# A change to a kernel

A Trainium2 kernel in raw Bass. Each change is traced through the code before it is run; then its result is given, and at the end why.

## The inputs

From the reference program:

~~~python
D_MODEL = 1024
BATCH = 1
SEQ = 1024
DEPTH = 1
EPS = 1e-6
POOL_WINDOWS = (2, 4, 8, 16)
POOL_GROUP = D_MODEL // 8
POOL_WIDTH = len(POOL_WINDOWS) * POOL_GROUP
DIL_PAIRS = ((128, 1), (512, 4), (2048, 16))
DIL_HEADS_PER_GROUP = 4
DIL_HEADS = len(DIL_PAIRS) * DIL_HEADS_PER_GROUP
DIL_HEAD_DIM = 64
DIL_QKV_WIDTH = DIL_HEADS * DIL_HEAD_DIM
DIL_OUT_WIDTH = DIL_HEADS_PER_GROUP * DIL_HEAD_DIM
REL_BUCKETS = 32
REL_MAX_DIST = 2048
SB_HEADS = 4
SB_HEAD_DIM = 128
SB_WIDTH = SB_HEADS * SB_HEAD_DIM
SB_BLOCK = 128
S5_WIDTH = D_MODEL // 2
S5_CH = 16
S5_GROUPS = S5_WIDTH // S5_CH
S5_STATE = 64
FFN_HIDDEN = ((8 * D_MODEL + 3 * 256 - 1) // (3 * 256)) * 256
N_BRANCHES = 4
IN_WIDTH = POOL_WIDTH + 3 * DIL_QKV_WIDTH + 3 * SB_WIDTH + S5_WIDTH
BRANCH_WIDTHS = (POOL_WIDTH, DIL_OUT_WIDTH, SB_WIDTH, S5_WIDTH)
BRANCH_WIDTH = sum(BRANCH_WIDTHS)
DN_HEAD_DIM = 128
DN_WIDTH = D_MODEL // 2
DN_HEADS = DN_WIDTH // DN_HEAD_DIM
SHORT_CONV = 4
GLA_VAL_DIM = 128
def setup_inputs(seed=0):
    out = dict(first_inputs(seed))
    for name, value in second_inputs(seed + 1).items():
        if name != "x":
            out[name + "_2"] = value
    return out
def setup_inputs(seed=0):
    import zlib
    import numpy as np
    out = dict(_drawn_inputs(seed))
    spreads = {}
    factors = {'pool_scale': 3.018,
     's5_a_re': 200.0,
     's5_a_im': 62.72,
     's5_log_dt': 64.0,
     's5_b_re': 64.0,
     's5_b_im': 64.0,
     's5_c_re': 64.0,
     's5_c_im': 64.0,
     'ffn_norm_g': 2.955}
    for name, (base, spread) in spreads.items():
        noise = np.random.default_rng([zlib.crc32(name.encode()), seed]).standard_normal(out[name].shape)
        drawn = base * np.exp(spread * noise) if base else spread * noise
        out[name] = jnp.asarray(drawn.astype(out[name].dtype))
    for name, factor in factors.items():
        out[name] = (out[name] * factor).astype(out[name].dtype)
    return out
~~~

## The kernel

This version passes the check below. Parts that the changes do not touch are left out, as marked.

~~~python
import math
import numpy as np
import concourse.bass as bass
from concourse import mybir
from concourse.alu_op_type import AluOpType as ALU
F32 = mybir.dt.float32
F32R = mybir.dt.float32r
I32 = mybir.dt.int32
ACT = mybir.ActivationFunctionType
AXX = mybir.AxisListType.X
T = 1024
NEG = -1.0e30
# ... lines 13 to 34 left out
def shape_constants():
    c = {}
    i = np.arange(128)
    c["ident"] = np.eye(128, dtype=np.float32)
# ... lines 39 to 42 left out
    lev = -((i[:, None] % 2 == 1) & (i[None, :] == i[:, None] - 1)).astype(np.float32)
    c["lev"] = np.concatenate([lev] + [(i[:, None] >> l == i[None, :] >> l).astype(np.float32) for l in range(1, 7)], 1)
# ... lines 45 to 48 left out
    for g, w in enumerate((2, 4, 8, 16)):
# ... lines 50 to 53 left out
    for g, d in enumerate(DILS):
# ... lines 55 to 140 left out
TB = 4 * T
SHARED = {
    "parts_hi": "xn_hi gx_hi ys5_hi yp_hi yd_hi ysb_hi mx_hi hn_hi f1_hi ln0_hi ox_hi ln1_hi f2_hi",
    "parts_lo": "xn_lo gx_lo ys5_lo yp_lo yd_lo ysb_lo mx_lo hn_lo f1_lo ln0_lo ox_lo ln1_lo f2_lo",
    "pe_sums": "x_ss f1_ss rfin_ss ln0_s ln0_ss ln1_s ln1_ss ln2_s ln2_ss ln2_total gn_ss unit_ss ada_mm bias_mm pool_mm G_mm",
    "pe_turned": "s5_ut s5_wt s5_yt yd_t dil_vT sb_vT abt_t tok kt_t gl_kT",
# ... lines 147 to 154 stand in the diff
    "ln_x": "ln0_x ln1_x ln2_x",
    "ln_dve": "ln0_c ln1_c ln2_c ln0_mu ln1_mu ln2_mu ln2_rest ln2_sum ln2_d ln2_var ln0_w ln0_add ln1_add ln2_add",
    "ln_m": "ln0_m ln1_m",
    "sums_x": "x2 f1_x x1 f2_x",
# ... lines 159 to 168 left out
    "sb_pe": "sb_s sb_e sb_o",
    "sb_act": "sb_q0 sb_q sb_v sb_l sb_hi sb_w sb_ones",
    "sb_dve": "sb_sp sb_acc sb_z sb_vt sb_k sb_mo",
    "proj_act": "sm raw2 conv_silu z_out v_raw gqk put",
# ... lines 173 to 179 stand in the diff
    "gla_pe": "gl_g gl_at gl_s gl_o",
    "gla_act": "gl_a gl_l gl_e gl_kdt gl_oc",
    "gla_dve": "gl_d gl_kd gl_att gl_S gl_z gn_z gn_d",
}
# ... lines 184 to 198 left out
    def give(self, kind, *which):
        return self.count(kind, which, 1)
# ... lines 201 to 205 left out
    def then_inc(self, *a):
        return self
    def activation(self, *a, **k):
        return self
# ... lines 210 to 225 left out
    def scalar_tensor_tensor(self, *a, **k):
        return self
    def tensor_copy(self, *a, **k):
        return self
    def tensor_reduce(self, *a, **k):
        return self
    def tensor_scalar(self, *a, **k):
        return self
    def tensor_tensor(self, *a, **k):
        return self
    def tensor_tensor_scan(self, *a, **k):
        return self
    def transpose(self, *a, **k):
        return self
# ... lines 240 to 242 left out
    def wait_ge(self, kind, *which):
        if (kind, which) == (self.own, (0,)):
            return
        name, value = self.signals.at(kind, which)
        if value > self.past.get(name, 0):
            self.e.wait_ge(self.signals.sems[name], value)
            self.past[name] = value
    def step(self):
        self.n += 1
        return self.signals.give(self.own, self.n)
# ... lines 253 to 273 left out
def build(nc, A, out, scr, spill, bsc, hid):
    from contextlib import ExitStack
    ctx = ExitStack()
    with ctx:
        sig = Signals(lambda kind: ctx.enter_context(nc.semaphore(kind)))
        give, land = sig.give, sig.land
        named = [0]
        def mem(name, addr, shape, dt=F32):
            named[0] += 1
            h = nc.alloc_sbuf_tensor_at(f"{name}_{named[0]}", list(shape), dt, offset=addr)
            return h[tuple(slice(None) for _ in shape)]
        def tile(name, addr, dt=F32):
            return mem(name, addr, [128, T], dt)
# ... lines 287 to 293 left out
        ident = mem("ident", base + 1728, [128, 128])
# ... lines 295 to 297 left out
        ones = mem("ones", base + 2752, [128, 128])
# ... lines 299 to 358 left out
        def half_steps(pe, i, ps, xs, hf, order=None, done=True, signal=None):
            s, kt = place(i), PLAN[i][3]
            pe.wait_ge("w_lo", i)
            for at, k in enumerate(order or range(kt)):
                hi, lo, ready = xs[k]
                pe.wait_ge(*ready[hf])
                for n, (w, x) in enumerate(((whis, hi), (whis, lo), (wlos, hi))):
# ... lines 366 to 369 left out
        def product_steps(pe, ring, name, ft, xs, *until, k0=0, order=None):
# ... lines 371 to 376 left out
            for at, k in enumerate(order or range(kt)):
                hi, lo, ready = xs[k]
                pe.wait_ge(*ready)
                for n, (w, x) in enumerate(((whis, hi), (whis, lo), (wlos, hi))):
# ... lines 381 to 389 left out
        def sum_over_partitions(pe, ps, x, first, last, *signal):
            for h in range(2):
                ins = pe.e.matmul(ps[:, h * 512:(h + 1) * 512], ones, x[:, h * 512:(h + 1) * 512], start=first, stop=last)
            if signal:
                ins.then_inc(*give(*signal))
        def transposed(pe, ps, src, n, *signal):
            for j in range(n):
                ins = pe.e.transpose(ps[:, j * 128:(j + 1) * 128], src[:, j * 128:(j + 1) * 128], ident)
            ins.then_inc(*give(*signal))
        def inverse_root(act, dst, src, n, signal, tables=True):
# ... lines 400 to 402 left out
            act.e.activation(dst, src, ACT.Ln, scale=1.0 / n, bias=epsc).then_inc(*give(signal[0] + "_ln", *signal[1:]))
            act.wait_ge(signal[0] + "_ln", *signal[1:])
            act.e.activation(dst, dst, ACT.Exp, scale=-0.5).then_inc(*give(*signal))
# ... lines 406 to 422 left out
        def input_sp(sp):
# ... lines 424 to 435 left out
            sp.e.dma_start(ident, A["c_ident"]).then_inc(*land("c_ident"))
# ... lines 437 to 442 left out
        def input_pe(pe):
            total = psum.take(pe, [2], "x_ss", ("xn_rstd_ln", 1))
            pe.wait_ge("c_ones")
            for k in range(8):
                pe.wait_ge("x_sq", k, 0)
                pe.e.matmul(total[:, half[0]], ones, xtmp[k % 3][:, half[0]], start=(k == 0), stop=(k == 7)).then_inc(*give("x_ss", k, 0))
# ... lines 449 to 451 left out
            for k in range(8):
                next(steps[0])
                next(steps[1])
                if 3 <= k < 7:
                    pe.wait_ge("x_add", k - 3)
                    pe.e.matmul(total[:, half[1]], ones, squared[2 * k - 6], start=(k == 3), stop=(k == 6)).then_inc(*give("x_ss", k - 3, 1))
            pe.wait_ge("c_hot")
            pe.wait_ge("c_relb")
            rows = psum.take(pe, [3], "bias", ("bias_row", 1))
# ... lines 461 to 495 left out
        def input_dve(dve):
            dve.e.memset(ones, 1.0).then_inc(*give("c_ones"))
# ... lines 498 to 520 left out
            for g in range(3):
                dve.wait_ge("bias_mm", g)
                dve.wait_ge("c_pen")
                rows = psum.of("bias")[0:4, 512 * g:512 * g + 384] if g < 2 else psum.of("bias2")[0:4, 0:384]
# ... lines 525 to 628 left out
        def s5_coefficients(dve):
# ... lines 630 to 635 left out
            for m in (1, 2, 4):
                a, o = slice(1, m + 1), slice(m + 1, 2 * m + 1)
                bro = lambda x: x[:, m:m + 1, :].to_broadcast([128, m, 16])
# ... lines 639 to 649 left out
            b3 = lambda x: x.unsqueeze(2).to_broadcast([128, 16, 16])
# ... lines 651 to 678 left out
        for hf in range(2):
            turned = [(f"ut{hf}{fl}{x}", 1) for fl in range(2) for x in range(2)]
            SLOTS += turned + [(f"wt{hf}{n}", 1) for n in range(2)] if hf else [(f"wt{hf}{n}", 1) for n in range(2)] + turned
            SLOTS += [(f"turn{hf}", 7), (f"sin{hf}", 7), (f"rot{hf}", 7)]
            SLOTS += [(f"y{hf}{fl}", 1) for fl in range(2)]
# ... lines 684 to 695 left out
        def beside_pe(pe):
            def stream():
                for p, (name, ft) in enumerate(BESIDE):
# ... lines 699 to 752 left out
        def s5_pe(pe):
# ... lines 754 to 757 left out
            for hf in range(2):
                pk = [psum.take(pe, (pA, pB)[gl], f"s5k{hf}{gl}", ("s5_ks", hf, gl)) for gl in range(2)]
                pe.wait_ge("s5_cl", hf)
                for n in range(8):
                    i = 8 * hf + n
                    for gl in range(2):
                        rows = slice(64 * gl, 64 * gl + 64)
                        for m, (w, x) in enumerate(((Br, CL[0]), (Bi, CL[1]))):
                            ins = pe.e.matmul(pk[gl][0:16, 128 * n:128 * n + 128], w[rows, i, :],
# ... lines 767 to 769 left out
            for hf in range(2):
                def turned_inputs():
                    for fl in range(2):
                        f = 2 * hf + fl
                        dst = work[3 + fl]
# ... lines 775 to 777 left out
                        for q in range(8):
                            ins = pe.e.transpose(ps[:, 128 * q:128 * q + 128], U[:, f, q::8], ident)
                        ins.then_inc(*give("s5_ut", f, 0))
                        beside(f"ut{hf}{fl}0")
# ... lines 782 to 784 left out
                        beside(f"ut{hf}{fl}1")
# ... lines 786 to 794 left out
                for n in range(2):
                    pe.wait_ge("s5_wT", hf, n)
                    for q in range(8):
                        for gl in range(2):
                            ins = pe.e.matmul(pbu[n][64 * gl:64 * gl + 64, 128 * q:128 * q + 128], WT[n][:, q, 64 * gl:64 * gl + 64],
                                              Ug[:, 2 * q + gl, :], start=True, stop=True)
# ... lines 801 to 803 left out
                for fl in range(2):
                    f = 2 * hf + fl
                    ps = psum.take(pe, (pA, pB)[fl], f"s5y{f}", ("s5_yc", f, 1))
                    pe.wait_ge("s5_h", hf, 1)
                    for j in range(4):
                        for gl in range(2):
                            rows = slice(64 * gl, 64 * gl + 64)
                            n = 4 * fl + j
# ... lines 812 to 826 left out
        def s5_act(act):
# ... lines 828 to 835 left out
            for hf in range(2):
                for gl in range(2):
                    act.wait_ge("s5_kmm", hf)
                    g = slice(16 * hf + gl, 16 * hf + 16, 2)
                    act.e.copy(Ks[:, g, :], psum.of(f"s5k{hf}{gl}")[0:16, :].rearrange("p (a b) -> p a b", a=8)).then_inc(*give("s5_ks", hf, gl))
# ... lines 841 to 846 left out
            for hf in range(2):
                def turned_inputs():
                    for fl in range(2):
# ... lines 850 to 857 left out
                        act.e.copy(Ug[:, 8 * fl:8 * fl + 8, :], v8(psum.of(f"s5ut{f}1"))).then_inc(*give("s5_ug", f))
# ... lines 859 to 872 left out
                for fl in range(2):
                    f = 2 * hf + fl
                    act.wait_ge("s5_h", hf, 1)
                    for gl in range(2):
                        act.wait_ge("s5_y", f)
                        act.e.copy(work[fl].rearrange("p (t j g c) -> p g t j c", t=8, j=4, g=2)[:, gl, :, :, :],
                                   psum.of(f"s5y{f}").rearrange("p (g j t c) -> p g t j c", g=2, j=4, t=8)[:, gl, :, :, :]).then_inc(*give("s5_yc", f, gl))
# ... lines 880 to 1341 left out
        def dil_pe(pe):
# ... lines 1343 to 1358 left out
            def values(g, blk):
# ... lines 1360 to 1363 left out
                for h in range(4):
                    pe.wait_ge("dil_e", u, h)
                    for k in range(W // 128):
                        c0 = 256 - W + 128 * k
# ... lines 1368 to 1465 left out
        def dil_dve(dve):
# ... lines 1467 to 1471 left out
            def scores(g, blk):
# ... lines 1473 to 1485 left out
                if g == 2:
                    dve.wait_ge("c_blk")
                    dve.e.tensor_tensor(S[:, :, cs], S[:, :, cs], blkm.unsqueeze(1).to_broadcast([128, 4, 128]), ALU.add).then_inc(*dve.step())
# ... lines 1489 to 1562 left out
        def combine_act(act):
            i = begin_act(act, "w_in", 22)
            for g in range(3):
                act.wait_ge("comb_e", g)
                act.e.activation(dE[:, g, :, :], dE[:, g, :, :], ACT.Exp).then_inc(*give("comb_x", g))
# ... lines 1568 to 1578 left out
        def combine_dve(dve, beside):
# ... lines 1580 to 1597 left out
            for g in range(3):
# ... lines 1599 to 1602 left out
                for h in range(4):
                    v = dR[:, g, :, 64 * h:64 * h + 64]
                    dve.e.tensor_tensor(v, v, dE[:, g, :, HN_[h]:HN_[h] + 1].to_broadcast([128, 8, 64]), ALU.mult).then_inc(*dve.step())
# ... lines 1606 to 1714 left out
        def sb_act(act):
            def scores(u):
# ... lines 1717 to 1723 left out
                act.e.activation(t1[:, cs], t1[:, cs], ACT.Exp, scale=-1.0).then_inc(*act.step())
                act.wait_ge(*act.last)
                act.e.activation(t1[:, cs], t1[:, cs], ACT.Ln, bias=1.0).then_inc(*give("sb_l", n))
# ... lines 1727 to 1731 left out
            def weights(u):
# ... lines 1733 to 1735 left out
                if u["first"]:
                    act.wait_ge(*last_e)
                    act.e.activation(t1[:, cs], z[:, cs], ACT.Exp).then_inc(*give("sb_w", n))
                else:
                    act.wait_ge("sb_z", n)
                    act.e.activation(t1[:, cs], t1[:, cs], ACT.Exp).then_inc(*give("sb_w", n))
# ... lines 1742 to 2395 left out
        def tap(act, v, i):
# ... lines 2397 to 2399 left out
            act.e.activation(GCB[v], GSG[v][:, FPAD:], ACT.Identity, scale=vec("fconv", 88 + ft), bias=vec("fconv_b", ft)).then_inc(*give("f2_tap", v, i))
        def ffn2_act(act):
            _, _, ga, ba = COMB[1]
# ... lines 2403 to 2408 left out
            for n, (i, v) in enumerate(plain):
# ... lines 2410 to 2445 left out
            for c, k0, n in PARTS:
                for ft in range(16 if c == LAST else 8):
                    if ft < 8:
                        begin_act(act, "w_down2", ft, k0)
                    if c == 0:
# ... lines 2451 to 2458 left out
                        act.e.activation(X1[:, ft, :], X1[:, ft, :], ACT.Identity, scale=ga[:, ft:ft + 1], bias=ba[:, ft:ft + 1]).then_inc(*give("res", ft))
# ... lines 2460 to 2463 left out
        def ffn2_dve(dve):
# ... lines 2465 to 2482 left out
            for n, (i, v) in enumerate(plain):
# ... lines 2484 to 2541 left out
        COMB = [[comb[:, 32 * n + 8 * j:32 * n + 8 * j + 8] for j in range(4)] for n in range(2)]
# ... lines 2543 to 2551 left out
        def comb_dve(dve):
            for n, (g, o, sc, sh) in enumerate((("ln0_g", "ln0_b", sc_a, sh_a), ("ln1_g", "ln1_b", sc_f, sh_f))):
                gs, bs, ga, ba = COMB[n]
# ... lines 2555 to 2560 left out
                dve.e.tensor_scalar(ba, vec(o, 0, 8), ALPHA, None, ALU.mult).then_inc(*give("cmb", n))
        def ln_sum_pe(pe, ln, hf, total, ready):
            ps = bank.take(pe, [6], f"{ln}_s{hf}", (f"{ln}_mu", hf))
            pe.wait_ge(*ready, hf)
            pe.e.matmul(ps, ones, total[:, half[hf]], start=True, stop=True).then_inc(*give(f"{ln}_s", hf))
        def ln_square(ln, k, hf):
            return ltmp[int(ln[2])][k % 4][:, half[hf if hf else k // 4]]
        def ln_square_pe(pe, ln, k, hf):
# ... lines 2569 to 2571 left out
            pe.e.matmul(bank.of(f"{ln}_ss{hf}"), ones, ln_square(ln, k, hf), start=(k == 0), stop=(k == 7)).then_inc(*give(f"{ln}_ss", k, hf))
        def ln_total_pe(pe, ln):
            ps = bank.take(pe, [7], f"{ln}_ss0", (f"{ln}_root_ln", 0))
            pe.wait_ge(f"{ln}_add", 7)
            pe.e.matmul(ps, ones, ln_square(ln, 0, 0), start=True, stop=True).then_inc(*give(f"{ln}_ss", 7, 0))
# ... lines 2577 to 2606 left out
        def ln_last_act(act, ln, k, hf, X):
            x = X[:, k, half[hf]]
            act.wait_ge(f"{ln}_x", k, hf)
            if ln == "ln2":
                act.e.activation(x, x, ACT.Identity, scale=vec("ln2_g", k), bias=vec("ln2_b", k)).then_inc(*give("xo", k, hf))
# ... lines 2612 to 2615 left out
            act.e.activation(modulated(k, hf), x, ACT.Identity, scale=gs[:, k:k + 1], bias=bs[:, k:k + 1]).then_inc(*give(f"{ln}_m", k, hf))
# ... lines 2617 to 2648 left out
        def ln0_sum_pe(pe, hf):
            ps = bank.take(pe, [7], f"ln0_s{hf}", ("ln0_mu", hf))
            pe.wait_ge("t1_sum", 7, hf)
            pe.e.matmul(ps, ones, tail_sum[hf], start=True, stop=True).then_inc(*give("ln0_s", hf))
        def ln0_rfin_pe(pe, hf):
            ps = bank.take(pe, [6], f"rfin{hf}", ("rfin_ln", hf))
            pe.wait_ge("t1_add", 7, hf)
            pe.e.matmul(ps, ones, tail_sq[:, half[hf]], start=True, stop=True).then_inc(*give("rfin_ss", hf))
        ln0_squares = L0[0][0:4] + between[9:13]
        def ln0_total_pe(pe):
            ps = bank.take(pe, [7], "ln0_ss0", ("ln0_w", 0))
            pe.wait_ge("ln0_add", 7)
            pe.e.matmul(ps, ones, ln0_squares[0], start=True, stop=True).then_inc(*give("ln0_ss", 7, 0))
# ... lines 2662 to 2665 left out
        def ln0_square_pe(pe, k, hf):
# ... lines 2667 to 2669 left out
            pe.e.matmul(bank.of(f"ln0_ss{hf}"), ones, L0[hf][k % 4], start=(k == 0), stop=(k == 7)).then_inc(*give("ln0_ss", k, hf))
# ... lines 2671 to 2683 left out
        def ln0_last_act(act, k, hf):
            gs, bs = COMB[0][0:2]
            t = L0[hf][k % 4]
            act.wait_ge("cmb", 0)
# ... lines 2688 to 2690 left out
            act.e.activation(t, X2[:, k, half[hf]], ACT.Identity, scale=gs[:, k:k + 1], bias=bs[:, k:k + 1]).then_inc(*give("ln0_m", k, hf))
# ... lines 2692 to 2779 left out
        m_addr = heap
        upper = mem("upper", y_at + 2 * TB, [128, 128])
        mS = mem("mS", y_at + 8704, [128, 128])
        mT = mem("mT", y_at + 9216, [128, 128])
# ... lines 2784 to 2793 stand in the diff
        wk = [tile("wk", wk_at + n * TB) for n in range(4)]
        VT = [mem("VT", heap + n * TB, [128, 8, 128]) for n in range(4)]
        O0 = PLAN.index(("w_o", 0, 0, 8))
        at_heap, at_ft, at_g, at_a = (lambda n: heap + n * TB), (lambda n: ft_at + n * TB), (lambda n: ft_at + (8 + n) * TB), y_at + TB
# ... lines 2798 to 2807 left out
        WK_AT = {u[0:2]: n for n, u in enumerate(WK_USES)}
# ... lines 2809 to 2814 left out
        def proj_dst(ft):
            h = ft % 4
            return FT[h][0] if ft < 4 else FT[h][1] if ft < 8 else work_tile("v", ft)
# ... lines 2818 to 2835 left out
        ST1_IN = {start + G_STEPS.index("st1"): hp for hp, start in enumerate(G_FROM)}
# ... lines 2837 to 2845 left out
        def gla_pe(pe, hp, step):
# ... lines 2847 to 2854 left out
            def states(c0, n, ring):
                ps = psum.take(pe, ring, f"gls{hp}{c0}", ("gl_S", hp, c0 + n - 1, 1))
                pe.wait_ge("gl_kdt", hp)
                pe.wait_ge("vt", 21 + 2 * hp)
                for c in range(c0, c0 + n):
                    r = slice(64 * (c % 2), 64 * (c % 2) + 64)
                    x = 512 * (c % 2) + 256 * ((c - c0) // 2)
                    ins = pe.e.matmul(ps[:, x:x + 256], kdt[hp][r, c // 2, :], vt[r, c // 2, :], start=True, stop=True)
                ins.then_inc(*give("gl_s", hp, c0))
            def outputs():
                pos = [psum.take(pe, ring, f"glo{hp}{hh}", ("gl_oc", hp, hh)) for hh, ring in enumerate(([3], dense))]
# ... lines 2866 to 2899 left out
            elif step == "root":
                for hh, ring in enumerate(([3], dense)):
# ... lines 2902 to 2905 left out
        def gla_act(act, hp, step):
            b, tA, tB = gb_[hp], gA[hp], gB[hp]
            if step == "gate":
# ... lines 2909 to 2912 left out
                act.e.activation(tA, psum.of(f"glg{hp}"), ACT.Identity, bias=vec("gla_bg", hp)).then_inc(*give("gl_a", hp))
# ... lines 2914 to 2916 left out
                act.e.activation(tB, tB, ACT.Exp, scale=-1.0).then_inc(*act.step())
                act.wait_ge(*act.last)
                act.e.activation(tB, tB, ACT.Ln, bias=1.0).then_inc(*give("gl_l", hp))
            elif step == "exp":
                act.e.preload_act_table_set("natural_log_exp_and_others")
                act.wait_ge("gl_d", hp)
                act.e.activation(tB, tB, ACT.Exp).then_inc(*give("gl_e", hp, 0))
                act.e.activation(tA, b, ACT.Exp).then_inc(*give("gl_e", hp, 1))
                act.wait_ge("gl_e", hp, 1)
                act.e.activation(b, b, ACT.Exp, scale=-1.0).then_inc(*give("gl_e", hp, 2))
                act.e.activation(gel[hp], gbl[hp], ACT.Exp).then_inc(*give("gl_e", hp, 3))
# ... lines 2928 to 2953 left out
        def gla_dve(dve, hp, step):
            b, tA, tB, bl = gb_[hp], gA[hp], gB[hp], gbl[hp]
            q, k, S = GQ[hp], GK[hp], GS[hp]
            def masked(hh):
                dve.wait_ge("gl_at", hp, hh)
                dve.wait_ge("c_mG")
                dve.e.tensor_tensor(gat[hp][:, hh, :, :], psum.of(f"gla{hp}{hh}").rearrange("p (a b) -> p a b", a=8),
                                    mG.unsqueeze(1).to_broadcast([128, 8, 128]), ALU.mult).then_inc(*give("gl_att", hp, hh))
            def states(c0, n):
                for c in range(c0, c0 + n):
                    dve.wait_ge("gl_s", hp, c0)
                    dve.wait_ge("gl_e", hp, 3)
                    dve.wait_ge("gl_z", hp) if c == 0 else dve.wait_ge("gl_S", hp, c - 1, 1)
                    for hh in range(2):
                        rows = slice(64 * hh, 64 * hh + 64)
                        x = 512 * (c % 2) + 256 * ((c - c0) // 2) + 128 * hh
                        dve.e.scalar_tensor_tensor(S[rows, c + 1, :], S[rows, c, :], gel[hp][rows, c:c + 1],
                                                   psum.of(f"gls{hp}{c0}")[rows, x:x + 128], ALU.mult, ALU.add).then_inc(*give("gl_S", hp, c, hh))
            if step == "sum":
# ... lines 2973 to 2983 left out
                dve.e.tensor_copy(bl.unsqueeze(2), b3[:, :, 63:64]).then_inc(*dve.step())
                dve.wait_ge(*dve.last)
                dve.e.tensor_tensor(tB.rearrange("p (c t) -> p c t", t=64), bl.unsqueeze(2).to_broadcast([128, 16, 64]), b3,
# ... lines 2987 to 3027 left out
        PARKED = [FT[0][0], FT[0][1], FT[1][0], FT[1][1], VT[0], VT[1]]
# ... lines 3029 to 3039 left out
        def proj_sp(sp):
            puts = iter(range(8))
            for slot, (kind, ft) in enumerate(PROJ):
                begin_sp(sp, "w_in2", ft)
                if slot == 0:
                    sp.wait_ge("ln0_lo", 7, 1)
                    sp.e.dma_start(g2, A["gate2"]).then_inc(*land("c_g2"))
                    for name, dst in (("upper", upper), ("mG", mG), ("mS", mS), ("mT", mT), ("lev", lev)):
# ... lines 3048 to 3080 left out
        def proj_pe(pe):
# ... lines 3082 to 3087 left out
            def gates():
                ps = psum.take(pe, dense, "abt", ("abt", 1))
# ... lines 3090 to 3092 left out
            def decays():
                ps = psum.take(pe, dense, "G", ("G", 1))
                pe.wait_ge("la")
                pe.wait_ge("c_upper")
                pe.e.matmul(ps[:, 0:32], upper, fl(la), start=True, stop=True).then_inc(*give("G_mm", 0))
                ps = psum.take(pe, dense, "gl", ("gl",), ("kl_sum",))
                pe.e.matmul(ps[:, 0:32], ones, fl(la), start=True, stop=True).then_inc(*give("G_mm", 1))
# ... lines 3100 to 3118 left out
            for slot, (kind, ft) in enumerate(PROJ):
# ... lines 3120 to 3144 left out
        def proj_act(act):
            later = []
            puts = iter(range(8))
            def put():
                _, _, ga, ba = COMB[0]
                k = next(puts, None)
                if k is not None:
                    act.wait_ge("ln0_lo", k, 1)
                    act.e.activation(X2[:, k, :], X2[:, k, :], ACT.Identity, scale=ga[:, k:k + 1], bias=ba[:, k:k + 1]).then_inc(*give("put", k))
# ... lines 3154 to 3160 left out
            def gates():
                act.wait_ge("abt", 1)
                act.e.activation(beta, abt[:, :, 4:8], ACT.Sigmoid).then_inc(*give("beta"))
                act.e.preload_act_table_set("natural_log_exp_and_others")
                act.e.activation(na, vec("alog", 0, 4), ACT.Exp).then_inc(*give("na"))
                act.wait_ge("la_raw")
                act.e.activation(t1_, la, ACT.Abs).then_inc(*act.step())
                act.wait_ge(*act.last)
                act.e.activation(t1_, t1_, ACT.Exp, scale=-1.0).then_inc(*act.step())
                act.wait_ge(*act.last)
                act.e.activation(t1_, t1_, ACT.Ln, bias=1.0).then_inc(*give("la_soft"))
                later.append(lambda: later.append(decays))
            def decays():
                act.e.preload_act_table_set("natural_log_exp_and_others")
                act.wait_ge("G_mm", 1)
                act.e.activation(fl(gl), psum.of("gl")[:, 0:32], ACT.Exp).then_inc(*give("gl"))
                act.wait_ge("kl_sum")
# ... lines 3178 to 3183 stand in the diff
                act.e.copy(work_tile("raw", ft), psum.of(i)).then_inc(*give("raw2", ft))
                projected(slot)
                act.wait_ge("conv", ft)
                act.e.activation(proj_dst(ft), proj_dst(ft), ACT.Silu).then_inc(*give("conv_silu", ft))
# ... lines 3188 to 3198 left out
            for slot, (kind, ft) in enumerate(PROJ):
# ... lines 3200 to 3234 left out
        def proj_dve(dve):
# ... lines 3236 to 3241 left out
            def gates():
                dve.wait_ge("abt_t")
                v = psum.of("abt").rearrange("p (a c) -> p a c", a=8)
                dve.e.tensor_copy(abt[:, :, 0:4], v[:, :, 0:4]).then_inc(*give("abt", 0))
                dve.e.tensor_copy(abt[:, :, 4:8], v[:, :, 32:36]).then_inc(*give("abt", 1))
                dve.wait_ge("abt", 1)
                dve.e.tensor_tensor(la, abt[:, :, 0:4], vec("dtb", 0, 4).unsqueeze(1).to_broadcast([128, 8, 4]), ALU.add).then_inc(*give("la_raw"))
                dve.wait_ge("la_soft")
                dve.e.scalar_tensor_tensor(la, la, 0.0, t1_, ALU.max, ALU.add).then_inc(*dve.step())
                dve.wait_ge("na")
# ... lines 3252 to 3257 stand in the diff
                dve.e.tensor_copy(fl(G), psum.of("G")[:, 0:32]).then_inc(*give("G", 0))
                dve.e.tensor_scalar(fl(nG), psum.of("G")[:, 0:32], -1.0, None, ALU.mult).then_inc(*give("G", 1))
                dve.wait_ge("gl")
                dve.wait_ge("G", 0)
# ... lines 3262 to 3267 stand in the diff
                w = [vec("conv", 12 * j + ft) for j in range(4)]
                if ft >= 8:
                    work_free(dve, "v", ft)
                elif ft % 4 >= 2:
# ... lines 3272 to 3283 left out
            def token(ft):
                dve.wait_ge("tok", ft)
                if ft < 16:
# ... lines 3287 to 3292 left out
                    dve.wait_ge("beta")
                    dve.e.tensor_tensor(VT[h], psum.of(f"tok{ft}").rearrange("p (a b) -> p a b", a=8),
                                        beta[:, :, h].unsqueeze(2).to_broadcast([128, 8, 128]), ALU.mult).then_inc(*give("vt", ft))
# ... lines 3296 to 3303 left out
            for slot, (kind, ft) in enumerate(PROJ):
# ... lines 3305 to 3320 left out
        Z, AT = (mem(n, area[a], [128, 8, 512]) for n, a in (("Z", 0), ("AT", 2)))
# ... lines 3322 to 3325 left out
        PREP = [[(2 * (b % 4) + x, 2 * (b // 4) + hh) for x in range(2) for hh in range(2)] for b in range(8)]
        LANES = ((0, 2), (4, 6), (1, 3), (5, 7))
        sl = [slice(128 * n, 128 * n + 128) for n in range(4)]
        v3 = lambda z: z.rearrange("p (n c) -> p n c", n=4)
# ... lines 3330 to 3332 left out
        i4 = by_pairs2(ident, 1).to_broadcast([128, 4, 32, 2, 2])
# ... lines 3334 to 3343 left out
        def inverse_at(b, l, wb):
            return Z[:, b, :] if l % 2 else wb[3]
        def prep_pe(pe, ring, b, wb):
            Mm, Tm, Yy, Ml = wb
            yield
            ps = bank.take(pe, ring, f"bg{b}", ("pp_ex", b))
            pe.wait_ge("pp_lb", b)
            for n in range(4):
                ins = pe.e.matmul(ps[:, sl[n]], Ml[:, sl[n]], upper, start=True, stop=True)
            ins.then_inc(*give("pp_bg", b))
            yield
            ba = bank.take(pe, ring, f"ba{b}", ("pp_m", b))
            bq = bank.take(pe, ring, f"bq{b}", ("pp_at", b))
            for n, (c, h) in enumerate(PREP[b]):
                cc = slice(128 * c, 128 * c + 128)
                kx, qx = FT[h][1], FT[h][0]
# ... lines 3360 to 3364 left out
                ka = pe.e.matmul(ba[:, sl[n]], kx[:, cc], kx[:, cc], start=True, stop=True)
                if n == 3:
                    ka.then_inc(*give("pp_a", b))
                kq = pe.e.matmul(bq[:, sl[n]], kx[:, cc], qx[:, cc], start=True, stop=True)
            kq.then_inc(*give("pp_q", b))
            yield
# ... lines 3371 to 3377 stand in the diff
                Zl = inverse_at(b, l, wb)
                even, odd = Zl[:, EVEN], Zl[:, ODD]
                Me = (Yy, Tm)[l % 2][:, PICKED]
                ps = bank.take(pe, ring, f"b1{b}{l}", ("pp_ye", b, l))
                pe.wait_ge("pp_z", b, l - 1)
# ... lines 3383 to 3385 left out
                for n in range(2):
                    ins = pe.e.matmul(ps[:, sl[n]], Me[:, sl[n]], odd[:, sl[n]], start=True, stop=True)
                ins.then_inc(*give("pp_y", b, l))
                ps = bank.take(pe, ring, f"b3{b}{l}", ("pp_tm", b, l))
                for n in range(2):
                    ins = pe.e.transpose(ps[:, sl[n]], even[:, sl[n]], ident)
                ins.then_inc(*give("pp_zT", b, l))
                yield
                ps = bank.take(pe, ring, f"b2{b}{l}", ("pp_z", b, l))
                pe.wait_ge("pp_ye", b, l)
                pe.wait_ge("pp_tm", b, l)
                for n in range(2):
                    ins = pe.e.matmul(ps[:, sl[n]], Tm[:, sl[n]], Yy[:, sl[n]], start=True, stop=True)
                ins.then_inc(*give("pp_tx", b, l))
                yield
# ... lines 3401 to 3411 stand in the diff
            yield
            yield
            yield
            for l in range(1, 7):
                act.wait_ge("pp_zT", b, l)
# ... lines 3417 to 3422 stand in the diff
        def prep_pool(pool, b, wb):
            Mm, Tm, Yy, Ml = wb
            def picked(l):
                pool.wait_ge("pp_at", b)
                if l > 2:
                    pool.wait_ge("pp_y", b, l - 2)
                pool.e.tensor_copy((Yy, Tm)[l % 2][:, PICKED].rearrange("p (q s) -> p q s", s=1 << l), even_blocks(Mm, l)).then_inc(*give("pp_mc", b, l))
# ... lines 3430 to 3440 left out
        def prep_dve(dve, b, wb, before):
            Mm, Tm, Yy, Ml = wb
            ATb = AT[:, b, :]
            if before is None:
                dve.wait_ge("prod", O0 - 1)
            else:
# ... lines 3447 to 3455 stand in the diff
            dve.wait_ge("c_mS")
            dve.e.scalar_tensor_tensor(v3(Tm), v3(bg), -1.0, mS.unsqueeze(1).to_broadcast([128, 4, 128]), ALU.mult, ALU.add).then_inc(*give("pp_d", b, 0))
            dve.wait_ge("c_mT")
# ... lines 3459 to 3485 stand in the diff
                dve.wait_ge("pp_at", b)
                dve.wait_ge("pp_y", b, l)
                dve.e.tensor_tensor(v2(Yy[:, EVEN]), v2(bank.of(f"b1{b}{l}")[:, EVEN]), m, ALU.mult).then_inc(*give("pp_ye", b, l))
# ... lines 3489 to 3494 stand in the diff
        KT2 = [mem("KT", at_heap(4 + h), [128, 8, 128]) for h in range(4)]
        small = [mem("small", y_at + n * TB // 8, [128, 128]) for n in range(16)] + [mem("small", at_g(0) + n * TB // 8, [128, 128]) for n in range(4)]
        OD = wk
        St_ = [[small[2 * h], small[2 * h + 1]] for h in range(4)]
# ... lines 3499 to 3504 left out
        def group(c, h):
            return 4 * (h // 2) + c // 2, sl[2 * (c % 2) + h % 2]
        def delta_sp(sp):
# ... lines 3508 to 3510 left out
            for n in range(4):
                sp.wait_ge("pp_z", (2, 6)[n // 2], 6)
# ... lines 3513 to 3515 left out
            for n in range(4):
                sp.wait_ge("pp_z", (3, 7)[n // 2], 6)
# ... lines 3518 to 3522 left out
        def norm_pe(pe, ring, f, hf):
            ps = bank.take(pe, ring, f"gn{f}{hf}", ("gn_root_ln", f, hf))
            pe.wait_ge("gn_sq", f, hf)
            pe.e.matmul(ps, ones, nrm[f][hf], start=True, stop=True).then_inc(*give("gn_ss", f, hf))
# ... lines 3527 to 3553 left out
        def chunk_pe(pe):
            rc = [banks[4 + h] for h in range(4)]
            for c in range(8):
                if c:
# ... lines 3558 to 3563 stand in the diff
                yield
                for h in range(4):
                    b, s = group(c, h)
                    pe.wait_ge("pp_ec", b, 6)
                    if c:
                        pe.wait_ge("rd", c, h)
                    else:
# ... lines 3571 to 3575 left out
                        pe.wait_ge("pp_z", b, 6)
                    pe.e.matmul(rc[h][:, 128:256], Z[:, b, s], rb_[h] if c else VT[h][:, 0, :], start=(c == 0), stop=True,
                                skip_group_check=True).then_inc(*give("rc_v", c, h))
                yield
                for h in range(4):
                    b, s = group(c, h)
# ... lines 3582 to 3603 left out
        def chunk_dve(dve):
            for c in range(8):
                if c:
                    for h in range(4):
# ... lines 3608 to 3613 left out
                        dve.wait_ge("eG")
                        dve.e.scalar_tensor_tensor(rb_[h], banks[4 + h][:, 0:128], eG[:, c, h:h + 1], VT[h][:, c, :],
# ... lines 3616 to 3618 left out
                if c < 7:
                    for h in range(4):
# ... lines 3621 to 3624 left out
                        else:
                            dve.wait_ge("S", c, h)
                            dve.wait_ge("gl")
                            dve.e.scalar_tensor_tensor(Sn, St_[h][c % 2], gl[:, c, h:h + 1], p3, ALU.mult, ALU.add).then_inc(*give("S", c + 1, h))
# ... lines 3629 to 3638 left out
        def delta_pe(pe):
# ... lines 3640 to 3642 left out
            def rest(s):
                if s in KT_AT:
# ... lines 3645 to 3649 left out
                    for x in range(2):
                        ps = bank.take(pe, ring, f"kt{h}{x}", ("kt", h, x))
                        for n in range(4):
                            ins = pe.e.transpose(ps[:, sl[n]], FT[h][1][:, chunk(4 * x + n)], ident)
# ... lines 3654 to 3706 left out
        def delta_dve(dve):
            def rest(s):
                if s in KT_AT:
                    h = KT_AT[s]
                    for x in range(2):
                        dve.wait_ge("kt_t", h, x)
                        dve.wait_ge("kl")
                        dve.wait_ge("away7", "lo")
                        dve.wait_ge("away10", "hi")
                        dve.e.tensor_tensor(KT2[h][:, 4 * x:4 * x + 4, :], v3(bank.of(f"kt{h}{x}")),
                                            kl[:, 4 * x:4 * x + 4, h].unsqueeze(2).to_broadcast([128, 4, 128]), ALU.mult).then_inc(*give("kt", h, x))
# ... lines 3718 to 3727 left out
            lanes = [prep_dve(dve, LANES[n][0], WB[n], None) for n in range(4)]
            then = [prep_dve(dve, LANES[n][1], WB[n], LANES[n][0]) for n in range(4)]
# ... lines 3730 to 3857 left out
        def ln2_pe(pe):
# ... lines 3859 to 3861 left out
            pe.e.matmul(s, ones, rest, start=True, stop=False).then_inc(*give("ln2_total", 0))
            pe.wait_ge("ln2_c", 7, 1)
            pe.e.matmul(s, ones, X1[:, 7, half[1]], start=False, stop=True).then_inc(*give("ln2_s", 2))
            ss = bank.take(pe, [7], "ln2_ss1", ("ln2_var",))
            pe.wait_ge("ln2_sum", 6)
            pe.e.matmul(ss, ones, total, start=True, stop=False).then_inc(*give("ln2_total", 1))
            pe.wait_ge("ln2_sq", 7, 1)
            pe.e.matmul(ss, ones, ln2_square(7), start=False, stop=True).then_inc(*give("ln2_ss", 7, 1))
# ... lines 3870 to 3992 left out
def layouts(i):
# ... lines 3994 to 4005 left out
    for b, n in enumerate((512, 256, 512, 512)):
# ... lines 4007 to 4054 left out
~~~

## The check

Each version is built for the chip and then run in the instruction-level simulator with its race detector on. The run must end, and the outputs must be finite and agree with the reference within bounds. A version can fail by a data race, a semaphore race, a deadlock, NaN or inf, wrong values, a read of memory that it has not written, or a refusal by the build. The simulator fills memory that was never written with NaN and refuses most reads of bytes that still belong to an earlier tile.

## Change 1, to the kernel above

~~~diff
--- before.py
+++ after.py
@@ -147,8 +147,8 @@
     "act_roots": "xn_rstd_ln xn_rstd f1_root_ln f1_root rfin_ln rfin ln0_root_ln ln0_root ln1_root_ln ln1_root ln2_root_ln ln2_root "
                  "gn_root_ln gn_root unit_root_ln unit_root",
     "act_squares": "x_sq sq t1_sq ln0_sq ln1_sq ln2_sq ln2_mu_sq gn_sq unit_sq",
-    "act_gates": "beta na la_soft gl kl eG_exp",
-    "dve_gates": "abt la_raw la G kl_sum eG cmb",
+    "act_gates": "beta na la_soft gl kl eG_exp ln_beta",
+    "dve_gates": "abt la_raw la G kl_sum eG cmb beta_floor Gb",
     "s5_act": "s5_ua s5_ug s5_wT s5_ks s5_sin s5_yc s5_u",
     "s5_dve": "s5_w s5_cl s5_turn s5_rot s5_h s5_hz s5_yu",
     "s5_pe": "s5_kmm s5_bu s5_y",
@@ -173,7 +173,7 @@
     "proj_dve": "conv unit vt",
     "prep_pe": "pp_bg pp_a pp_q pp_t pp_y pp_zT pp_tx",
     "prep_act": "pp_ex pp_e1 pp_e2 pp_tm pp_ec",
-    "prep_dve": "pp_ye pp_lb pp_d pp_m pp_at pp_l pp_z",
+    "prep_dve": "pp_ye pp_lb pp_d pp_m pp_at pp_l pp_z pp_qx",
     "chunk_pe": "rc_k rc_v rc_s rc_o",
     "chunk_act": "vn od",
     "chunk_dve": "kt rd S",
@@ -2784,10 +2784,12 @@
         lev = mem("lev", y_at + 9728, [128, 896])
         abt = mem("abt", y_at + 13312, [128, 8, 8])
         beta, la, t1_, gl, G, nG, eG, kl = (mem("g", y_at + 13568 + 128 * n, [128, 8, 4]) for n in range(8))
+        Gb = t1_
         na = mem("na", y_at + 14592, [128, 4])
         fl = lambda z: z.rearrange("p a b -> p (a b)")
         ft_at = y_at + 14656
-        FT = [[tile("FT", ft_at + (2 * h + n) * TB) for n in range(2)] for h in range(4)]
+        FQ = mem("FT", ft_at, [128, 4, 2, T])
+        FT = [[FQ[:, h, n, :] for n in range(2)] for h in range(4)]
         mG = mem("mG", ft_at + 10 * TB, [128, 128])
         g2 = mem("g2", ft_at + 10 * TB + 512, [128, 256])
         wk_at = ft_at + 10 * TB + 1536
@@ -3178,6 +3180,8 @@
                 act.e.activation(fl(kl), fl(kl), ACT.Exp).then_inc(*give("kl"))
                 act.wait_ge("G", 0)
                 act.e.activation(fl(eG), fl(G), ACT.Exp).then_inc(*give("eG_exp"))
+                act.wait_ge("beta_floor")
+                act.e.activation(fl(Gb), fl(Gb), ACT.Ln).then_inc(*give("ln_beta"))
             def conv(i, ft):
                 work_free(act, "raw", ft)
                 act.wait_ge("prod", i)
@@ -3252,6 +3256,8 @@
                 dve.e.tensor_scalar(na, na, -1.0, None, ALU.mult).then_inc(*dve.step())
                 dve.wait_ge(*dve.last)
                 dve.e.tensor_tensor(la, la, na.unsqueeze(1).to_broadcast([128, 8, 4]), ALU.mult).then_inc(*give("la"))
+                dve.wait_ge("beta")
+                dve.e.tensor_scalar(Gb, beta, 1e-36, None, ALU.max).then_inc(*give("beta_floor"))
                 later.append(lambda: later.append(decays))
             def decays():
                 dve.wait_ge("G_mm", 0)
@@ -3262,6 +3268,8 @@
                 dve.e.tensor_tensor(fl(kl), psum.of("gl")[:, 0:32], fl(G), ALU.subtract).then_inc(*give("kl_sum"))
                 dve.wait_ge("eG_exp")
                 dve.e.scalar_tensor_tensor(fl(eG), fl(eG), -1.0, fl(beta), ALU.mult, ALU.mult).then_inc(*give("eG"))
+                dve.wait_ge("ln_beta")
+                dve.e.tensor_tensor(fl(Gb), fl(Gb), fl(G), ALU.add).then_inc(*give("Gb"))
             def conv(ft):
                 projected()
                 r, dst = work_tile("raw", ft), proj_dst(ft)
@@ -3371,7 +3379,7 @@
             ps = bank.take(pe, ring, f"bt{b}", ("pp_z", b, 0))
             pe.wait_ge("pp_l", b, 0)
             for n in range(4):
-                ins = pe.e.transpose(ps[:, sl[n]], Ml[:, sl[n]], ident)
+                ins = pe.e.transpose(ps[:, sl[n]], Z[:, b, sl[n]], ident)
             ins.then_inc(*give("pp_t", b))
             yield
             for l in range(1, 7):
@@ -3401,11 +3409,12 @@
         def prep_act(act, b, wb):
             Mm, Tm, Yy, Ml = wb
             yield
+            act.wait_ge("pp_d", b, 0)
+            for n, (c, h) in enumerate(PREP[b]):
+                act.wait_ge("Gb")
+                act.e.activation(Tm[:, sl[n]], Tm[:, sl[n]], ACT.Exp, bias=Gb[:, c, h:h + 1]).then_inc(*give("pp_e1", b, n))
             act.wait_ge("pp_d", b, 1)
             act.e.activation(Ml, bank.of(f"bg{b}"), ACT.Exp).then_inc(*give("pp_ex", b))
-            for n, (c, h) in enumerate(PREP[b]):
-                act.wait_ge("G", 0)
-                act.e.activation(Tm[:, sl[n]], Tm[:, sl[n]], ACT.Exp, bias=G[:, c, h:h + 1]).then_inc(*give("pp_e1", b, n))
             for n, (c, h) in enumerate(PREP[b]):
                 act.wait_ge("G", 1)
                 act.e.activation(Yy[:, sl[n]], Yy[:, sl[n]], ACT.Exp, bias=nG[:, c, h:h + 1]).then_inc(*give("pp_e2", b, n))
@@ -3417,6 +3426,8 @@
                 act.wait_ge("pp_tx", b, l - 1) if l > 1 else act.wait_ge("pp_m", b)
                 act.e.copy(Tm[:, EVEN], bank.of(f"b3{b}{l}")[:, EVEN]).then_inc(*give("pp_tm", b, l))
                 act.wait_ge("pp_z", b, l - 1)
+                if l == 1:
+                    act.wait_ge("pp_qx", b)
                 act.e.copy(next_place(inverse_at(b, l + 1, wb), l, 0), runs(inverse_at(b, l, wb)[:, EVEN], l)).then_inc(*give("pp_ec", b, l))
                 yield
                 yield
@@ -3447,9 +3458,9 @@
                 dve.wait_ge("pp_z", before, 6)
                 dve.wait_ge("pp_ec", before, 6)
             dve.wait_ge("la")
-            for n, (c, h) in enumerate(PREP[b]):
-                ins = dve.e.tensor_scalar(Ml[:, sl[n]], ones, la[:, c, h:h + 1], None, ALU.mult)
-                ins.then_inc(*(give("pp_lb", b) if n == 3 else dve.step()))
+            c0, h0 = PREP[b][0]
+            dve.e.tensor_copy(Ml.rearrange("p (x h c) -> p x h c", x=2, h=2),
+                              la[:, c0:c0 + 2, h0:h0 + 2].unsqueeze(3).to_broadcast([128, 2, 2, 128])).then_inc(*give("pp_lb", b))
             yield
             bg = bank.of(f"bg{b}")
             dve.wait_ge("pp_bg", b)
@@ -3459,27 +3470,24 @@
             dve.e.tensor_tensor(v3(Yy), v3(bg), mT.unsqueeze(1).to_broadcast([128, 4, 128]), ALU.add).then_inc(*give("pp_d", b, 1))
             yield
             ba, bq = bank.of(f"ba{b}"), bank.of(f"bq{b}")
-            for n, (c, h) in enumerate(PREP[b]):
-                dve.wait_ge("pp_a", b)
-                dve.wait_ge("pp_e1", b, 3)
-                ins = dve.e.scalar_tensor_tensor(Mm[:, sl[n]], ba[:, sl[n]], beta[:, c, h:h + 1], Tm[:, sl[n]], ALU.mult, ALU.mult)
-                ins.then_inc(*(give("pp_m", b) if n == 3 else dve.step()))
+            dve.wait_ge("pp_a", b)
+            dve.wait_ge("pp_e1", b, 3)
+            dve.e.tensor_tensor(Mm, ba, Tm, ALU.mult).then_inc(*give("pp_m", b))
+            dve.wait_ge("pp_m", b)
+            dve.wait_ge("c_lev")
+            dve.e.tensor_tensor(v3(Z[:, b, :]), v3(Mm), lev[:, 0:128].unsqueeze(1).to_broadcast([128, 4, 128]), ALU.mult).then_inc(*give("pp_l", b, 0))
             dve.wait_ge("pp_q", b)
             dve.wait_ge("pp_e2", b, 3)
             dve.e.tensor_tensor(ATb, bq, Yy, ALU.mult).then_inc(*give("pp_at", b))
-            for n, (c, h) in enumerate(PREP[b]):
-                qx = FT[h][0][:, 128 * c:128 * c + 128]
-                dve.wait_ge("pp_ex", b)
-                dve.e.tensor_tensor(qx, qx, Ml[:, sl[n]], ALU.mult).then_inc(*dve.step())
-            dve.wait_ge(*dve.last)
-            dve.wait_ge("pp_m", b)
-            dve.wait_ge("c_lev")
-            dve.e.tensor_tensor(v3(Ml), v3(Mm), lev[:, 0:128].unsqueeze(1).to_broadcast([128, 4, 128]), ALU.mult).then_inc(*give("pp_l", b, 0))
             yield
             dve.wait_ge("pp_t", b)
             for w, part in enumerate((EVEN, ODD)):
                 ins = dve.e.tensor_tensor(by_pairs(Z[:, b, part], 4), by_pairs2(bank.of(f"bt{b}"), 4)[:, :, :, w, :], i4[:, :, :, w, :], ALU.add)
                 ins.then_inc(*(give("pp_z", b, 0) if w else dve.step()))
+            dve.wait_ge("pp_ex", b)
+            dve.wait_ge("pp_at", b)
+            qx = FQ[:, h0:h0 + 2, 0, 128 * c0:128 * c0 + 256].rearrange("p h (x c) -> p x h c", x=2)
+            dve.e.tensor_tensor(qx, qx, Ml.rearrange("p (x h c) -> p x h c", x=2, h=2), ALU.mult).then_inc(*give("pp_qx", b))
             yield
             for l in range(1, 7):
                 m = lev[:, 128 * l:128 * l + 128].unsqueeze(1).to_broadcast([128, 2, 128])
@@ -3489,6 +3497,8 @@
                 yield
                 dve.wait_ge("pp_tx", b, l)
                 dve.wait_ge("pp_z", b, l - 1)
+                if l == 1:
+                    dve.wait_ge("pp_qx", b)
                 dve.e.tensor_tensor(next_place(inverse_at(b, l + 1, wb), l, 1), runs(inverse_at(b, l, wb)[:, ODD], l), runs(bank.of(f"b2{b}{l}")[:, EVEN], l),
                                     ALU.subtract).then_inc(*give("pp_z", b, l))
                 yield
@@ -3558,6 +3568,7 @@
                     for h in range(4):
                         pe.wait_ge("S", c, h)
                         pe.wait_ge("od", c - 1, h)
+                        pe.wait_ge("pp_qx", group(c, h)[0])
                         pe.e.matmul(rc[h][:, 0:128], FT[h][1][:, chunk(c)], St_[h][c % 2], start=True, stop=True, skip_group_check=True)
                         pe.e.matmul(rc[h][:, 384:512], St_[h][c % 2], FT[h][0][:, chunk(c)], start=False, stop=False,
                                     skip_group_check=True).then_inc(*give("rc_k", c, h))
~~~

### Trace

1. The hunks in order.
 - SHARED: `ln_beta` joins the act_gates semaphore, `beta_floor Gb` join dve_gates, `pp_qx` joins prep_dve.
 - Memory: `Gb = t1_`. The eight FT tiles become views of `FQ` [128,4,2,T] at the same `ft_at`.
 - proj_act decays: Ln of Gb in place.
 - proj_dve gates: Gb = max(beta, 1e-36). decays: Gb += G.
 - prep_pe: the transpose reads `Z[:, b, sl[n]]` instead of Ml.
 - prep_act: the Tm exponentials come before the Ml exponential and use bias Gb. A `pp_qx` wait is added at l = 1.
 - prep_dve: one broadcast copy fills Ml, one multiply makes Mm, the lev product goes to Z, and the q scaling moves behind `pp_z` 0 as one 4-D multiply. A `pp_qx` wait is added at l = 1.
 - chunk_pe: a `pp_qx` wait before the q read.

2. Are the semaphore groups single-engine? act_gates gets `ln_beta` from the activation queue only. dve_gates gets `beta_floor` and `Gb` from DVE, and prep_dve gets `pp_qx` from DVE. Each is incremented by one in-order queue, as its neighbours are, so no counter gains a second incrementer.

3. FQ addresses: `FQ[:, h, n, :]` starts at (2h+n)*4096 bytes, which is the old `ft_at + (2 * h + n) * TB`. For h=3, n=1 it starts at 28672 and ends at 32768 = 8 TB. mG at 10 TB is untouched.

4. Can the floor overwrite t1_ while it is still being read? DVE reads t1_ in `scalar_tensor_tensor(la, la, 0.0, t1_, ...)` with `dve.step()`, then scales na with another step, then executes `dve.wait_ge(*dve.last)`. The later step's count covers both. The floor write comes after that. The activation engine's last t1_ write is `la_soft`, which DVE awaited. `dve.wait_ge("beta")` orders the beta read. This is ordered.

5. Gb chain: ACT waits `beta_floor`, runs Ln, gives `ln_beta`; DVE waits `ln_beta`, adds G (already awaited by `dve.wait_ge("G", 0)`), gives `Gb`. Is there a cycle? `beta_floor` is issued in DVE's gates(), before decays is even appended, and needs ACT's beta, behind the waits for la_soft and na, all three given in ACT's gates(). ACT gives `eG_exp` before waiting on `beta_floor`, and DVE needs `eG_exp` before `ln_beta`. No cycle. Ln belongs to the preloaded `natural_log_exp_and_others` set, which the Trainium skill's ScalarE page says holds both exp and ln. The smallest input 1e-36 gives about -82.9, finite.

6. Ml fill. PREP[b] is (2(b%4)+x, 2(b//4)+hh), with n = 2x+hh. For b=0, c0=0 and h0=0; for b=5, c0=2 and h0=2; for b=7, c0=6 and h0=2. `la[:, c0:c0+2, h0:h0+2]` broadcast to [128,2,2,128] and written to `p (x h c)` puts la[:, c0+x, h0+hh] in slice 2x+hh, as before. The last slice, la[:, 6:8, 2:4], stays in bounds of [8,4]. Both operands have three free dimensions, as does the retained `by_pairs2` multiply operand.

7. Does the reordered ACT block race? Tm: DVE writes it with `pp_d` 0, ACT waits that and exponentiates in place. Meanwhile DVE reads bank bg for `pp_d` 1, but ACT touches only SBUF then. The read of bank bg by ACT still waits `pp_d` 1, so the two readers do not meet in one bank, which the Trainium skill's PSUM page makes an error. Ml is overwritten by that exponential after `pp_d` 1, itself behind `pp_bg`, so PE's read of Ml is done. Yy is read after the same wait.

8. Mm = ba * Tm, with Tm = exp(-bg + mS + G + ln beta). beta and G are both per-partition columns for (c,h), so the factor beta*exp(G - bg) is the old one. Only one input is in PSUM. Bank ba is released by `pp_m`, the sole read. The Mm read for Z waits `pp_m`.

9. Z as the holder of the level-0 product: DVE writes it and gives `pp_l`. PE waits `pp_l`, transposes four slices into bt, gives `pp_t`. DVE waits `pp_t`, then overwrites Z with `pp_z` 0. Write, read and overwrite are chained. Is the earlier first write into area[0] safe against old tenants? The lines defining the area are left out. The waits that used to stand between were `pp_q`, `pp_e2`, `pp_ex`, printed as prep events. `prod` O0-1 or the `before` waits, `la`, `pp_bg` and `pp_a` still precede it. Nothing printed shows a tenant freed only by the dropped ones.

10. Ml as decay: ACT writes it (`pp_ex`), and DVE reads it for q after `wait_ge("pp_ex", b)`. Next writers: `inverse_at(b, 2, wb)` is wb[3] = Ml, written at l=1 by ACT (`next_place(..., l, 0)`) and by DVE. Both carry `pp_qx`. At l=2 the target is `inverse_at(b,3)` = Z, and at l=3 Ml again, later still. For the next group in the lane, the Ml copy waits `pp_z` before,6, a larger count of the same prep_dve semaphore, past `pp_qx`.

11. q scaling: `FQ[:, h0:h0+2, 0, 128*c0:128*c0+256]` becomes [p,x,h,c], matching Ml's (x h c). For b=7 the columns are 768..1023 and h=2,3. PE's unscaled read `pp_q` ended before `pp_at`. The later scaled reader, chunk_pe, waits `pp_qx` of `group(c,h)[0]` = 4*(h//2)+c//2: c=1,h=0 gives 0; c=4,h=3 gives 6; c=7,h=3 gives 7. Each equals the PREP group of that (c,h). At c=0 the printed code has no state product.

12. Could the new l=1 waits lock up? DVE gives `pp_qx` after `pp_z` 0 and needs only `pp_ex` and `pp_at`. ACT gave `pp_ex` before its loop. PE needs neither for `pp_zT` or `pp_y` at l=1 beyond `pp_z` 0 and the pool copy, which needs `pp_at`. No circle closes.

13. Pool copies: l=1 writes Tm and l=2 writes Yy, both after `pp_at`, which now follows `pp_m` and `pp_l` on DVE. Tm and Yy reads are finished by then. Bank bt is released by `pp_z` 0, after its reads.

14. Weighing. The riskiest new access is the early lev product into Z, closed by `pp_l` and `pp_t` for its own use. Next is the delayed read of Ml, closed by the two l=1 `pp_qx` waits. The one thing not printed is the history of area[0]. No fault is shown, so the forecast is a pass.

Verdict before the run: it passes the check (chance of passing: 88 in 100).

### Result

The version passed the check. It also gave the right result on a Trainium2 chip.

## Why change 1 passed

A near version read memory that it had not written, or went out of bounds:

~~~text
RuntimeError: Attempt to read data for sbuf tensor FQ_280_328 (id: 285) accessed memory that's potentially conflicting with
  - FT_272_320 (line 283, 
~~~

From that version to this one:

~~~diff
--- before.py
+++ after.py
@@ -2789,6 +2789,6 @@
         fl = lambda z: z.rearrange("p a b -> p (a b)")
         ft_at = y_at + 14656
-        FT = [[tile("FT", ft_at + (2 * h + n) * TB) for n in range(2)] for h in range(4)]
-        FQ = mem("FQ", ft_at, [128, 4, 2, T])
+        FQ = mem("FT", ft_at, [128, 4, 2, T])
+        FT = [[FQ[:, h, n, :] for n in range(2)] for h in range(4)]
         mG = mem("mG", ft_at + 10 * TB, [128, 128])
         g2 = mem("g2", ft_at + 10 * TB + 512, [128, 256])
~~~

The place most easily broken is the ownership of the q bytes. Projection and PE use `FT[h][0]`. The merged multiply instead reads and writes `FQ[:, h0:h0 + 2, 0, 128 * c0:128 * c0 + 256]`, across two heads. In this version `FQ = mem("FT", ft_at, [128, 4, 2, T])` is the only allocation, and `FT = [[FQ[:, h, n, :] for n in range(2)] for h in range(4)]` takes views of it. Every write through `FT` is therefore a write to the tensor that `FQ` reads.

The near version kept eight `tile("FT", ...)` allocations and laid a separate `mem("FQ", ft_at, ...)` over the same bytes. Its message refuses a read of `FQ_280_328` as conflicting with `FT_272_320`. The read is likely the q scaling, since `qx` is the printed use of `FQ`; the message does not name the instruction. The rule comes from the check and the message: most reads of bytes that still belong to one tensor are refused under an overlapping other one. The addresses are equal, so on a chip the same bytes would be read (not run).

The moved scaling is also ordered. `pp_ex` and `pp_at` precede it, `pp_qx` holds both l = 1 writers off `Ml`, and `chunk_pe` waits for `pp_qx` before its state product reads q.

The trace in hindsight. The forecast was right. Steps 10 and 11 decided the ordering: the two l = 1 waits protect `Ml`, and the groups recount as 0, 6 and 7. Step 3 recounts correctly, 28672 to 32768, but compares addresses only. Equal addresses also hold in the near version that failed, so the single-allocation point, noted in step 1 as "views of `FQ`", was never tested. One detail is false: step 6 calls the retained `by_pairs2` instruction a multiply, but it is printed with `ALU.add`; its three free dimensions are right. Step 9's list of dropped waits is also short: before the change the first write into `Z` came after `pp_t` too. Step 9 rested on left-out lines about `area[0]`; the pass shows no conflict there in the simulated run, and the chip gave the right result.

To carry over. When a change merges per-head tiles into one wide access, check that the wide tensor and the old names come from one allocation, besides checking that their addresses agree. Then check that each later reader or overwriter waits for the moved instruction.
